# A change to a kernel

A Trainium2 kernel in raw Bass. Each change is traced through the code before it is run; then its result is given, and at the end why.

## The inputs

From the reference program:

~~~python
D_MODEL = 1024
BATCH = 1
SEQ = 256
DEPTH = 2
CHUNK = 64
Q_BLOCK = 128
CONV_DIM = D_MODEL // 2
CONV_WIDTH = 3
HG_HEADS = 4
HG_DK = 128
HG_DV = (D_MODEL // 2) // HG_HEADS
HG_FDIM = HG_HEADS * HG_DK
HG_WIDTH = HG_HEADS * HG_DV
SB_HEADS = 16
SB_HEAD_DIM = D_MODEL // SB_HEADS
SB_WIDTH = SB_HEADS * SB_HEAD_DIM
D_FF = 4 * D_MODEL
N_EVEN = (DEPTH + 1) // 2
N_ODD = DEPTH // 2
AB_IN = 3 * CONV_DIM + 2 * HG_FDIM + 2 * HG_WIDTH
AB_MIX = CONV_DIM + HG_WIDTH
AB_SPLITS = [CONV_DIM, 2 * CONV_DIM, 3 * CONV_DIM,
             3 * CONV_DIM + HG_FDIM, 3 * CONV_DIM + 2 * HG_FDIM,
             3 * CONV_DIM + 2 * HG_FDIM + HG_WIDTH]
EPS = 1e-6
SSM_GROUP = 16
N_GROUPS = D_MODEL // SSM_GROUP
SSM_STATE = 64
N_HEADS = 16
HEAD_DIM = D_MODEL // N_HEADS
ATTN_DIM = N_HEADS * HEAD_DIM
D_FF_2 = 4 * D_MODEL
N_A_LAYERS = DEPTH // 2
N_B_LAYERS = DEPTH - N_A_LAYERS
RMS_EPS = 1e-6
DT_MIN = 1e-3
DT_MAX = 1e-1
_drawn_inputs = setup_inputs
def setup_inputs(seed=0):
    out = dict(first_inputs(seed))
    for name, value in second_inputs(seed + 1).items():
        if name != "x":
            out[name + "_2"] = value
    return out
def setup_inputs(seed=0):
    import zlib
    import numpy as np
    out = dict(_drawn_inputs(seed))
    spreads = {}
    factors = {'norm_mix': 4.422,
     'norm_mlp': 20.273,
     'hg_norm': 64.0,
     'lb_logits': 6.332,
     'q_norm': 200.0,
     'k_norm': 200.0,
     'mix_norm_2': 60.011,
     'ssm_log_dt_2': 27.096,
     'ssm_a_re_2': 64.0,
     'ssm_a_im_2': 24.896,
     'ssm_b_re_2': 36.504,
     'ssm_b_im_2': 34.632,
     'ssm_c_re_2': 35.336,
     'ssm_c_im_2': 35.848,
     'kv_norm_2': 57.532,
     'mlp_norm_2': 31.239,
     'w_qkv': 5.119,
     'w_out_c': 5.06,
     'b_f_2': 7.678}
    for name, (base, spread) in spreads.items():
        noise = np.random.default_rng([zlib.crc32(name.encode()), seed]).standard_normal(out[name].shape)
        drawn = base * np.exp(spread * noise) if base else spread * noise
        out[name] = __import__('jax').numpy.asarray(drawn.astype(out[name].dtype))
    for name, factor in factors.items():
        out[name] = (out[name] * factor).astype(out[name].dtype)
    return out
~~~

## The kernel

This version passes the check below. Parts that the changes do not touch are left out, as marked.

~~~python
from contextlib import ExitStack
import numpy as np
import concourse.bass as bass
from concourse import mybir
F32 = mybir.dt.float32
F32R = mybir.dt.float32r
I32 = mybir.dt.int32
ALU = mybir.AluOpType
ACT = mybir.ActivationFunctionType
AX = mybir.AxisListType
P = 128
D = 1024
S = 256
KT = D // P
# ... lines 15 to 19 left out
START_GROUPS = 4
ADA_COLS = 7 * 512 + P
# ... lines 22 to 24 left out
HD = D // HEADS
ARENA = 24576
GROUPS = 64
GC = 16
# ... lines 29 to 47 left out
class Signal:
# ... lines 49 to 51 left out
    def mark(self, *key):
        self.n += 1
        self.table[(self.name,) + key] = self.n
        return self.sem, 1
    def at(self, *key):
        return self.sem, self.table.get((self.name,) + key, 1)
    def last(self):
        return self.sem, self.n
# ... lines 60 to 65 left out
def write(nc, p, out, table):
    ctx = ExitStack()
    with ctx:
        pe, vec, act, pool, sp = nc.tensor, nc.vector, nc.scalar, nc.gpsimd, nc.sync
# ... lines 70 to 73 left out
        def signal(name):
            return Signal(nc, ctx, table, name)
# ... lines 76 to 84 left out
        ada_rows = sb("ada_rows", [P, 4, P])
        cpad = sb("c_padded", [P, KT, 32])
        mod = sb("mod", [P, 2 * UNITS])
        ident = sb("ident", [P, P])
        ones = sb("ones", [P, P])
# ... lines 90 to 93 left out
        one = sb("one", [P, 1])
# ... lines 95 to 99 left out
        arena = sb("arena", [P, ARENA])
# ... lines 101 to 106 left out
        PS = ctx.enter_context(nc.psum_tensor("PS", [P, 4096], F32))
# ... lines 108 to 115 left out
        def carve(*sizes):
            o, got = 0, []
            for n in sizes:
                got.append(arena[:, o:o + n])
# ... lines 120 to 127 left out
        consts = signal("consts_ready")
        pool_step = signal("gpsimd_step")
        w_lo = signal("w_lo_ready")
        vec_mod = signal("modulation_ready")
        vec_norm = signal("vector_norm_step")
        vec_out = signal("vector_evacuated")
        vec_mlp = signal("vector_mlp_step")
        vec_mix = signal("vector_mixer_step")
        w_hi = signal("w_hi_ready")
        act_norm = signal("scalar_norm_step")
        ada_row = signal("ada_rows_copied")
        act_out = signal("scalar_evacuated")
        act_mlp = signal("scalar_mlp_step")
        act_mix = signal("scalar_mixer_step")
# ... lines 142 to 147 stand in the diff
        sgn, nsgn = small[:, 40:41], small[:, 41:42]
        u0, vt0 = carve(24 * S, NB * 512)
        u0 = u0.rearrange("p (m t) -> p m t", m=24)
        vt0 = vt0.rearrange("p (b n) -> p b n", b=NB)
        u1, vt1, work1 = carve(16 * S, NB * D, ARENA - 16 * S - NB * D)
        qk1 = u1.rearrange("p (m t) -> p m t", m=16)
        vt1 = vt1.rearrange("p (b n) -> p b n", b=NB)
        xn = arena[:, 20480:20480 + KT * S].rearrange("p (k t) -> p k t", k=KT)
# ... lines 156 to 158 left out
        squares0 = arena[:, 0:KT * S].rearrange("p (k t) -> p k t", k=KT)
        masks = [arena[:, ARENA - 1024 + n * P:ARENA - 1024 + (n + 1) * P] for n in range(8)]
        adaf = ada[:].rearrange("p s n -> p (s n)")
        squares_ssm = adaf[:, 2048:4096].rearrange("p (k t) -> p k t", k=KT)
        def pool_constants():
# ... lines 164 to 167 left out
            pool.memset(ones[:], 1.0 / D)
            pool.memset(ones_h[:], 1.0 / P)
            pool.memset(eps[:], EPS)
            pool.memset(one[:], 1.0)
            pool.memset(halfpi[:], float(np.pi / 2)).then_inc(*pool_step.mark())
            pool.wait_ge(*pool_step.last())
# ... lines 174 to 177 left out
            pool.wait_ge(*pool_step.last())
            pool.affine_select(out=jt[:], in_=jt[:], compare_op=ALU.not_equal, fill=1.0, base=64,
                               pattern=[[-1, P]], channel_multiplier=1).then_inc(*pool_step.mark())
            pool.wait_ge(*pool_step.last())
            pool.memset(blk[0:64, 0:64], 1.0 / HD).then_inc(*pool_step.mark())
            pool.wait_ge(*pool_step.last())
            pool.memset(blk[64:128, 64:128], 1.0 / HD).then_inc(*consts.mark())
            pool.wait_ge(*consts.last())
        def pool_masks():
            pool.memset(arena[:, ARENA - 1024:ARENA], 0.0).then_inc(*pool_step.mark())
            for lev in range(7):
                c = 2 ** lev
                view = masks[lev].rearrange("p (n a c) -> p n a c", a=2, c=c)
                pool.wait_ge(*pool_step.last())
                pool.memset(view[:, :, 1, :], 1.0).then_inc(*pool_step.mark())
            for lev in range(7):
# ... lines 194 to 196 left out
                pool.wait_ge(*pool_step.last())
# ... lines 198 to 200 left out
                pool.wait_ge(*pool_step.last())
# ... lines 202 to 204 left out
            pool.wait_ge(*consts.last())
            pool.tensor_copy(masks[7], ident[:]).then_inc(*pool_step.mark("masks"))
        xa_flat = xa[:].rearrange("p k t -> p (k t)")
        def ada_slot(g, kh):
            if g < START_GROUPS:
                n = 2 * g + kh
                return arena[:, 2048 * (n + 1):2048 * (n + 2)], ada_here[3 + n], 1
            n = 2 * (g - START_GROUPS) + kh
            if g >= 18:
                o = 10240 + n % 3 * 2048
                return arena[:, o:o + 2048], ada_here[n % 3], n // 3 + 1
            t = xa_flat if n % 3 == 2 else adaf[:, (n % 3) * 2048:(n % 3 + 1) * 2048]
            return t, ada_here[n % 3], n // 3 + 1
        def ada_load(queue, n):
            g, kh = START_GROUPS + n // 2, n % 2
            t, here, _ = ada_slot(g, kh)
            src = p["ada"][4 * g:4 * g + 4, :, kh * 512:(kh + 1) * 512].rearrange("a p n -> p a n")
            queue.dma_start(t.rearrange("p (a n) -> p a n", a=4), src).then_inc(here, 16)
        def pe_group(g, row_bank=7):
            if g >= START_GROUPS + 1:
                pe.wait_ge(*ada_row.at(g - 1))
            for kh in range(2):
                t, here, n = ada_slot(g, kh)
                t = t.rearrange("p (a k n) -> p a k n", a=4, k=4)
                pe.wait_ge(here, 16 * n)
                for k in range(4):
                    for a in range(4):
                        m = pe.matmul(PS[32 * a:32 * a + 32, row_bank * 512:row_bank * 512 + P],
                                      cpad[:, 4 * kh + k, :], t[:, a, k, :], start=kh == 0 and k == 0,
                                      stop=kh == 1 and k == 3, skip_group_check=True, tile_position=(0, 32 * a))
                m.then_inc(*ada_read.mark(2 * (g - START_GROUPS) + kh))
        def act_rows(g, row_bank=7):
            act.wait_ge(*ada_read.at(2 * (g - START_GROUPS) + 1))
            if g >= 4:
                act.wait_ge(*ada_col.at(g - 4))
            act.activation(ada_rows[:, g % 4, :], bank(row_bank, P), ACT.Copy).then_inc(*ada_row.mark(g))
            for n in (2 * (g - START_GROUPS) + 3, 2 * (g - START_GROUPS) + 4):
                if g >= START_GROUPS and n < 40:
                    ada_load(act, n)
        def pe_columns(g, at=ADA_COLS):
# ... lines 245 to 250 stand in the diff
                              ALU.add).then_inc(*vec_mod.mark(a1))
            vec.wait_ge(*vec_mod.last())
        def vec_gain(j, g, scale_cols):
            vec.scalar_tensor_tensor(gain[:], scale_cols, 1.0, g, ALU.add, ALU.mult).then_inc(
                *vec_norm.mark(j, "gain"))
            vec.wait_ge(*vec_norm.last())
        def act_prep(q):
            s = q % 2
# ... lines 259 to 271 left out
        def pe_up(q, o_of, token_major=False, wide=False, first=None, apart=False, norm=None, free=False):
# ... lines 273 to 276 left out
            def product(t, w, a, k, start, stop):
                c = slice(t * P, (t + 1) * P)
                if token_major:
                    return pe.matmul(o_of(t), a[:, k, c], w[:, k, :], start=start, stop=stop,
                                     skip_group_check=True)
                return pe.matmul(o_of(t), w[:, k, c], a[:, k, :], start=start, stop=stop, skip_group_check=True)
            if first is not None:
# ... lines 284 to 291 left out
                if norm is not None:
# ... lines 293 to 298 left out
                if norm is not None:
# ... lines 300 to 316 left out
        def pe_gemm(q0, n, evacuated, token_major=False, first=None, norm=None, after=None, free=False,
                    banks=None):
            for i in range(n):
# ... lines 320 to 324 left out
                if after is not None and i in after:
                    after[i]()
        def act_copies(q0, n, dst, token_major=False, scale=None, before_last=None):
            for i in range(n):
                q = q0 + i
                act_prep(q + 1)
                if i == n - 1 and before_last is not None:
                    before_last()
                act.wait_ge(*w_used.at(q))
                if scale is not None:
# ... lines 335 to 341 left out
        def vec_scaled(q0, n, dst, scale=None, before=None, after=None, b=0):
            for i in range(n):
                q = q0 + i
                vec_prep(q + 1)
                if before is not None and i in before:
# ... lines 347 to 349 left out
                if scale is None:
# ... lines 351 to 354 left out
                if after is not None and i in after:
                    after[i]()
        def vec_residual(q0, j, gate, g):
            for i in range(4):
# ... lines 359 to 363 left out
                for t in range(2):
                    tile = 2 * i + t
                    c = gate[:, tile:tile + 1] if gate is not None else one[:]
                    vec.scalar_tensor_tensor(x[:, tile, :], bank(q % 2)[:, t * S:(t + 1) * S], c,
                                             x[:, tile, :], ALU.mult, ALU.add).then_inc(
# ... lines 369 to 371 left out
        def act_residual(q0, j, g, n=4, between=None):
            per = KT // n
            for i in range(n):
                act_prep(q0 + i + 1)
                if between is not None and i in between:
                    between[i]()
# ... lines 378 to 397 left out
        def act_tile_hi(j, k, g, behind=None):
            act.wait_ge(*vec_norm.at(j, "x", k))
            if behind is not None:
# ... lines 401 to 425 left out
        def pe_strips(j):
            b = SUM_BANK[j] * 512
            for k in range(KT):
                a = k % 4
                pe.wait_ge(*act_norm.at(j, "sq", k))
                m = pe.matmul(PS[32 * a:32 * a + 32, b:b + S], ones[:, 0:32], SQUARES[j][:, k, :], start=k < 4,
                              stop=k >= 4, skip_group_check=True, tile_position=(0, 32 * a))
            m.then_inc(*pe_norm.mark(j, "strips"))
        def act_part(j):
            b = SUM_BANK[j] * 512
            act.wait_ge(*pe_norm.at(j, "strips"))
            act.activation(rstd[:], PS[:, b:b + S], ACT.Copy).then_inc(*act_norm.mark(j, "part"))
        def pe_sum(j):
            b = SUM_BANK[j] * 512 + S
            pe.wait_ge(*act_norm.at(j, "part"))
# ... lines 441 to 446 left out
        def vec_rstd(j):
            vec.wait_ge(*act_norm.at(j, "root"))
            vec.reciprocal(rstd[:], rstd[:]).then_inc(*vec_norm.mark(j, "rstd"))
            vec.wait_ge(*vec_norm.last())
# ... lines 451 to 463 left out
        def up_bank(l, c, t):
            if l < 2:
                return (6 if c == 1 else 4) + t, 0
            return 4 + c % 2, t * S
        def shift_out(c):
            return small[:, 44 + 2 * (c % 2):46 + 2 * (c % 2)]
        def up_view(l, c):
            b = up_bank(l, c, 0)[0] * 512
# ... lines 472 to 478 stand in the diff
                    pe.wait_ge(*act_mlp.at(l, 0 if c == 2 else c - 1, "relu"))
                elif l >= 2 and c >= 2:
                    pe.wait_ge(*vec_mlp.at(l, c - 2, "evacuated"))
                width = S + 2 if l < 2 else S
                def out_of(t):
                    b, o = up_bank(l, c, t)
                    return PS[:, b * 512 + o:b * 512 + o + width]
                pe_up(q, out_of, wide=l < 2, first=None if c else split_of(j), apart=l < 2,
                      norm=None if c else j)
            def down(q, c):
# ... lines 489 to 491 left out
                if c == MLP_CHUNKS - 1:
                    pe.wait_ge(*vec_mlp.at(l, c, "lo"))
                    pe.wait_ge(*w_lo.at(q, 1))
                    for n in range(KT):
                        for kk in range(2):
                            for w, a in ((wh, ah), (wh, al), (wl, ah)):
                                m = pe.matmul(PS[:, n * S:(n + 1) * S], w[:, kk, n * P:(n + 1) * P],
                                              a[:, kk * S:(kk + 1) * S], start=False,
                                              stop=kk == 1 and w is wl, skip_group_check=True)
# ... lines 501 to 505 left out
                for i, (w, a) in enumerate(((wh, ah), (wh, al), (wl, ah))):
                    pe.wait_ge(*(act_mlp.at(l, c, "hi"), vec_mlp.at(l, c, "lo"), w_lo.at(q, 0))[i])
                    for kk in range(2):
# ... lines 509 to 512 left out
                        for n in range(KT):
                            m = pe.matmul(PS[:, n * S:(n + 1) * S], w[:, kk, n * P:(n + 1) * P],
                                          a[:, kk * S:(kk + 1) * S],
                                          start=c == 0 and kk == 0 and n % 2 == 0 and i == 0, stop=False,
                                          skip_group_check=True)
                m.then_inc(*w_used.mark(q))
            if l < 2:
                pe.wait_ge(*vec_norm.at(j, "shift lo"))
            up(q0, 0)
            for c in range(MLP_CHUNKS):
# ... lines 523 to 535 stand in the diff
                if l < 2:
                    for t in range(2):
                        a = act_a[:, t * S:(t + 1) * S]
                        m = act.activation(a, a, ACT.Relu, bias=shift_out(c)[:, t:t + 1])
                    m.then_inc(*act_mlp.mark(l, c, "relu"))
                    act.wait_ge(*act_mlp.last())
                act.activation(act_a[:], act_a[:], ACT.Square).then_inc(*act_mlp.mark(l, c, "squared"))
            def split(c, q_before):
                act.wait_ge(*w_used.at(q_before))
                act.wait_ge(*act_mlp.at(l, c, "squared"))
                act.activation(ah[:], act_a[:], ACT.Copy).then_inc(*act_mlp.mark(l, c, "hi"))
            act_prep(q0 + 1)
            act_part(j)
            act_root(j)
            square(0)
            for c in range(MLP_CHUNKS - 1):
# ... lines 552 to 565 stand in the diff
            split(MLP_CHUNKS - 1, q - 1)
            if q + 1 < TOTAL:
                act_prep(q + 1)
        def vec_mlp_program(l, j, between=None):
            q0 = MLP_AT[l]
            a2 = act_a[:].rearrange("p (a t) -> p a t", a=2)
            def evacuate(q, c):
                vec.wait_ge(*w_used.at(q))
                if c:
                    vec.wait_ge(*vec_mlp.at(l, c - 1, "lo"))
                if l < 2:
                    b = up_bank(l, c, 0)[0] * 512 + S
                    vec.tensor_copy(shift_out(c), PS[:, b:b + 513:512])
                    m = vec.tensor_tensor(a2, up_view(l, c), rstd2, ALU.mult)
                else:
                    m = vec.scalar_tensor_tensor(a2, up_view(l, c), 0.0, rstd2, ALU.max, ALU.mult)
                m.then_inc(*vec_mlp.mark(l, c, "evacuated"))
            def split(c):
                vec.wait_ge(*act_mlp.at(l, c, "hi"))
                vec.tensor_tensor(al[:], act_a[:], ah[:].bitcast(F32), ALU.subtract).then_inc(
                    *vec_mlp.mark(l, c, "lo"))
            vec_prep(q0 + 1)
            vec_rstd(j)
            evacuate(q0, 0)
            for c in range(MLP_CHUNKS - 1):
                q = q0 + 2 * c + 1
                split(c)
                vec_prep(q + 1)
                if between is not None:
                    between(c, 0)
                evacuate(q, c + 1)
                vec_prep(q + 2)
                if between is not None:
                    between(c, 1)
            q = q0 + 2 * MLP_CHUNKS - 1
            split(MLP_CHUNKS - 1)
            if q + 1 < TOTAL:
                vec_prep(q + 1)
        def vec_mlp_end(l, j, gate, g=None):
            for n in range(KT + 2):
# ... lines 606 to 609 left out
                if n < KT:
                    vec.scalar_tensor_tensor(x[:, n, :], PS[:, n * S:(n + 1) * S],
                                             gate[:, n:n + 1] if gate is not None else one[:],
                                             x[:, n, :], ALU.mult, ALU.add).then_inc(*vec_norm.mark(j, "x", n))
                if n >= 2 and g is not None:
# ... lines 615 to 620 left out
        pre, suf, ql, kl, kk_, sc0, sc1, y_, t1, ql2, kl2, p_, cv, t0 = [
            arena[:, HG0 + n * 1024:HG0 + (n + 1) * 1024] for n in range(14)]
# ... lines 623 to 668 left out
        def pe_mixer0():
            for i in range(14):
# ... lines 671 to 674 left out
                if i - 1 in MIX0_GROUPS:
                    pe_columns(MIX0_GROUPS[i - 1])
                if i in MIX0_LEVELS:
                    pe_hgrn_level(MIX0_LEVELS[i])
                if i in MIX0_GROUPS:
                    pe_group(MIX0_GROUPS[i])
            pe_group(8)
            pe.wait_ge(*vec_mix.at("hgrn scores"))
            for h in range(HG_HEADS):
                o_h = PS[:, 2048 + h * S:2048 + (h + 1) * S]
                pe.matmul(o_h, vt0[:, 0, h * P:(h + 1) * P], sc0h[:, h, :], start=True, stop=False,
                          skip_group_check=True)
                pe.matmul(o_h[:, P:S], vt0[:, 1, h * P:(h + 1) * P], sc1h[:, h, :], start=False, stop=True,
                          skip_group_check=True).then_inc(*pe_mix.mark("hgrn out", h))
            pe_columns(8)
            for h in range(HG_HEADS):
                pe.wait_ge(*act_mix.at("hgrn squares", h))
                m = pe.matmul(PS[32 * h:32 * h + 32, 1024:1024 + S], ones_h[:, 0:32], heads(ql)[:, h, :],
                              start=True, stop=True, skip_group_check=True, tile_position=(0, 32 * h))
            m.then_inc(*pe_mix.mark("hgrn sums"))
            pe_group(9)
# ... lines 696 to 700 left out
            pe_columns(9)
        def hgrn_spread(h):
            return bank((2, 3, 6, 4)[h], S)
        def act_mixer0():
            for i in range(14):
# ... lines 706 to 712 left out
                if i in MIX0_GROUPS:
                    act_rows(MIX0_GROUPS[i])
# ... lines 715 to 722 left out
            act_rows(8)
# ... lines 724 to 733 left out
            act_rows(9)
# ... lines 735 to 737 left out
        def vec_hgrn_bounds():
            def settle():
                vec.wait_ge(*vec_mix.last())
# ... lines 741 to 750 left out
            vec.tensor_tensor(tmp, ex[:, 0:4], ex[:, 4:8], ALU.add).then_inc(*vec_mix.mark())
            settle()
            vec.tensor_tensor(tmp, tmp, ex[:, 8:12], ALU.add).then_inc(*vec_mix.mark())
# ... lines 754 to 758 left out
            vec.tensor_scalar(oml, lb, -1.0, 1.0, ALU.mult, ALU.add).then_inc(*vec_mix.mark("hgrn bounds"))
        def vec_mixer0():
            lb, oml = small[:, 16:20], small[:, 20:24]
            def settle():
                vec.wait_ge(*vec_mix.last())
            def forget():
                vec.wait_ge(*act_out.at(1))
                vec.wait_ge(*vec_mix.at("hgrn bounds"))
                for h in range(HG_HEADS):
                    vec.tensor_scalar(heads(pre)[:, h, :], hf[:, h, :], oml[:, h:h + 1], lb[:, h:h + 1],
                                      ALU.mult, ALU.add).then_inc(*vec_mix.mark())
                settle()
                vec.tensor_scalar(kk_, pre, -1.0, 1.0, ALU.mult, ALU.add).then_inc(*vec_mix.mark("hgrn keys"))
# ... lines 772 to 803 left out
            def conv_sum():
                for sh, tap, d in ((1, 1, t1), (2, 0, t0)):
                    vec.wait_ge(*act_mix.at("conv tap", tap))
                    settle()
                    vec.tensor_tensor(heads(cv)[:, :, sh:S], heads(cv)[:, :, sh:S], heads(d)[:, :, 0:S - sh],
                                      ALU.add).then_inc(*vec_mix.mark())
# ... lines 810 to 849 left out
                                         ALU.mult, ALU.mult).then_inc(*vec_mix.mark("hgrn weighted", h))
            vec.wait_ge(*act_mix.at("hgrn root"))
            vec.reciprocal(kl[:, 0:S], kl[:, 0:S]).then_inc(*vec_mix.mark("hgrn rstd"))
            for h in range(HG_HEADS):
                vec.wait_ge(*pe_mix.at("hgrn spread", h))
                vec.tensor_tensor(heads(y_)[:, h, :], heads(y_)[:, h, :], hgrn_spread(h), ALU.mult).then_inc(
                    *vec_mix.mark("hgrn y", 4 + h))
            for m in range(4, 8):
# ... lines 858 to 864 stand in the diff
            return (4 + 2 * (i % 2) + t) * 512
        def qkv_view(i):
            if i >= 8:
                return bank(4 + i % 2).rearrange("p (a n) -> p a n", a=2)
            return PS[:, 2048 + i % 2 * 1024:2048 + (i % 2 + 1) * 1024].rearrange("p (a n) -> p a n", a=2)[:, :, 0:S]
        STRIPS_AT = {2: 0, 4: 1, 6: 2, 8: 3}
        ROOT_AT = {3: 0, 5: 1, 7: 2, 9: 3}
        RSTD_AT = {4: 0, 8: 1, 9: 2, 10: 3}
# ... lines 873 to 878 left out
        def pe_head_strips(n):
            if n:
                pe.wait_ge(*act_mix.at("stick root", n - 1))
            for a in range(4):
                pe.wait_ge(*act_mix.at("stick squares", 2 * n + a // 2))
                m = pe.matmul(head_sums(n)[32 * a:32 * a + 32, :], blk[:, 0:P:4],
                              head_sq[n % 2][:, a * S:(a + 1) * S], start=True, stop=True, skip_group_check=True,
                              tile_position=(0, 32 * a))
            m.then_inc(*pe_mix.mark("stick sums", n))
        def pe_head_spread(n):
# ... lines 889 to 891 left out
            for a in (0, 2, 1, 3):
                if a == 1:
                    pe.wait_ge(*pe_mix.at("stick spread", n, 0))
                m = pe.matmul(PS[:, a * S:(a + 1) * S], half_heads[32 * a:32 * a + 32, :],
                              head_rs[n][32 * a:32 * a + 32, :], start=True, stop=True, skip_group_check=True,
# ... lines 897 to 899 left out
        def pe_qkv():
            pe.wait_ge(*vec_norm.at(2, "shift lo"))
            for i in range(12):
# ... lines 903 to 916 left out
                if i - 1 in QKV_GROUPS:
                    pe_columns(QKV_GROUPS[i - 1])
                if i in QKV_GROUPS:
                    pe_group(QKV_GROUPS[i])
        def act_qkv(shift):
            for i in range(12):
# ... lines 923 to 958 left out
                if i in QKV_GROUPS:
                    act_rows(QKV_GROUPS[i])
# ... lines 961 to 971 left out
        def vec_qkv(g, shift):
            def settle():
                vec.wait_ge(*vec_mix.last())
            for i in range(12):
# ... lines 976 to 981 left out
                if i == 2:
                    front, back = small[:, 50:51], small[:, 51:52]
                    vec.tensor_reduce(front, ident[:].rearrange("p (n a c) -> p n a c", n=4, a=2)[:, :, 0, :], AX.XY,
                                      ALU.add).then_inc(*vec_mix.mark())
                    settle()
                    vec.tensor_scalar(back, front, -1.0, 1.0, ALU.mult, ALU.add).then_inc(*vec_mix.mark())
                    settle()
                    for c, ind in ((0, front), (64, back)):
                        vec.tensor_scalar(half_heads[:, c:c + 64], ones[:, 0:64], ind, float(D // 16), ALU.mult,
                                          ALU.mult).then_inc(*vec_mix.mark())
                if i == 7:
                    for k in range(KT):
                        vec.wait_ge(*act_norm.at(2, "hi in full", k))
                        vec.scalar_tensor_tensor(hl[:, k, :], xn[:, k, :], shift[:, k:k + 1],
                                                 hh[:, k, :].bitcast(F32), ALU.add, ALU.subtract).then_inc(
# ... lines 997 to 1014 left out
        bt = [arena[:, WA + n * W:WA + (n + 1) * W] for n in range(4)]
        om = [arena[:, WA + (4 + n) * W:WA + (5 + n) * W] for n in range(4)]
        late = arena[:, WA + 8 * W:WA + 9 * W]
        mask_f, half_heads = [arena[:, WA + 9 * W + n * P:WA + 9 * W + (n + 1) * P] for n in range(2)]
        prs = [arena[:, WB + n * (W + 2):WB + (n + 1) * (W + 2)] for n in range(2)]
        swt = [arena[:, WB + 800 + n * W:WB + 800 + (n + 1) * W] for n in range(4)]
        head_rs = [arena[:, WB + 2400 + n * S:WB + 2400 + (n + 1) * S] for n in range(4)]
        head_sq = [arena[:, 22528 + n * 1024:23552 + n * 1024] for n in range(2)]
        def pe_pair_out(name, pr, wt, vt):
            for b in range(NB):
                for n in range(2):
# ... lines 1026 to 1030 left out
                    m = pe.matmul(o, vt[:, b, h * HD:(h + 1) * HD], w[:, S:W] if b else w[:, 0:S], start=b == 0,
                                  stop=b == 1, skip_group_check=True, tile_position=(0, HD * n))
# ... lines 1033 to 1042 left out
        def pool_stick():
            pool.wait_ge(*vec_norm.at(2, "x", 0))
            pool.memset(mask_f, -1e30).then_inc(*pool_step.mark())
            pool.wait_ge(*pool_step.last())
# ... lines 1047 to 1050 left out
        def pe_stick(side):
            lower, later = ah[:, 0:P], ah[:, P:S].unsqueeze(1).to_broadcast([P, 2, P])
            def scores(pr):
# ... lines 1054 to 1056 left out
                for c, w, b in ((0, P, 0), (P, S, 1)):
                    for n in range(2):
                        if pr and c == 0:
                            pe.wait_ge(*act_mix.at("stick om", 2 * pr - 2 + n))
                        rows = slice(HD * n, HD * n + HD)
                        pe.matmul(bank(n)[:, c:c + w], qk1[rows, pr, b * P:(b + 1) * P], qk1[rows, 8 + pr, 0:w],
                                  start=c == 0, stop=False, skip_group_check=True)
                for n in range(2):
                    pe.matmul(diagonal(bank(n)), lower, later, start=False, stop=True,
                              skip_group_check=True).then_inc(*pe_mix.mark("stick scores", 2 * pr + n))
# ... lines 1067 to 1111 left out
        def vec_stick(side):
            def settle():
                vec.wait_ge(*vec_mix.last())
# ... lines 1115 to 1143 left out
        to_out, toep, to_state = [arena[:, n * 8192:(n + 1) * 8192] for n in range(3)]
        bs, bsw, b_bar, jb_bar = [arena[:, 10240 + n * 1024:11264 + n * 1024] for n in range(4)]
# ... lines 1146 to 1154 left out
        def act_ssm_load_weights():
            w0 = GROUPS * 3
            act.wait_ge(*vec_mod.at(96))
            act.dma_start(arena[:, 10240:12288], p["ssm_in"][:, w0:w0 + 2048]).then_inc(ssm_here, 16)
# ... lines 1159 to 1162 left out
        def act_ssm_rotations():
# ... lines 1164 to 1167 left out
            act.wait_ge(*act_mix.last())
            act.activation(co, co, ACT.Sin, scale=-1.0, bias=halfpi[:]).then_inc(*act_mix.mark("ssm rotation"))
        def vec_ssm_angles():
# ... lines 1171 to 1180 left out
            vec.wait_ge(*vec_mix.last())
            vec.tensor_tensor(den, den, tt, ALU.add).then_inc(*vec_mix.mark())
            vec.tensor_scalar(rn, th, 1.0 / TWO_PI, ROUND, ALU.mult, ALU.add).then_inc(*vec_mix.mark())
            vec.wait_ge(*vec_mix.last())
            vec.tensor_scalar(rn, rn, -ROUND, None, ALU.add).then_inc(*vec_mix.mark())
            vec.reciprocal(den, den).then_inc(*vec_mix.mark())
            for part in (PI_A, PI_B, PI_C):
                vec.wait_ge(*vec_mix.last())
                vec.scalar_tensor_tensor(th, rn, -part, th, ALU.mult, ALU.add).then_inc(*vec_mix.mark())
            vec.wait_ge(*vec_mix.last())
# ... lines 1191 to 1193 left out
        def pool_settle():
            pool.wait_ge(*pool_step.last())
        def pool_inputs_to_states():
# ... lines 1197 to 1203 left out
            def cmul(o_r, o_i, a_r, a_i, b_r, b_i):
# ... lines 1205 to 1211 left out
                gtt(o_i, o_i, tu, ALU.add).then_inc(*pool_step.mark())
# ... lines 1213 to 1217 left out
            pool.tensor_scalar(nr, lr, -1.0, None, ALU.add).then_inc(*pool_step.mark())
# ... lines 1219 to 1224 left out
            gtt(wr, wr, tt, ALU.add)
# ... lines 1226 to 1230 left out
        def vec_table(n):
# ... lines 1232 to 1238 left out
            vec.wait_ge(*vec_mix.last())
            i, part = (n - 8) % 24 // 3, (n - 8) % 3
# ... lines 1241 to 1248 left out
            elif n == 4:
                summed(b_bar, prod, ALU.add)
# ... lines 1251 to 1256 left out
            elif n < 32 and part == 0:
                times(prod, jb_bar, powi[7 - i])
            elif n < 32 and part == 1:
                vec.tensor_tensor(gic(to_state)[:, :, i, :], gc(b_bar), wide(powr[7 - i]), ALU.mult).then_inc(
                    *vec_mix.mark("table", n))
            elif n < 32:
                vec.tensor_tensor(gic(to_state)[:, :, i, :], gic(to_state)[:, :, i, :], gc(prod), ALU.add).then_inc(
                    *vec_mix.mark("table", n))
            elif part == 0:
                vec.tensor_tensor(gic(to_out)[:, :, i, :], gc(cs), wide(powr[i + 1]), ALU.mult).then_inc(
                    *vec_mix.mark("table", n))
            elif part == 1:
# ... lines 1269 to 1279 left out
        def pe_ssm_taps(c):
            if c == 8:
                pe.wait_ge(*vec_mix.at("table", 31))
            if c in (8, 9):
                for n in range(8 * (c - 8), 8 * (c - 7)):
                    if n % 4 == 0 and c == 9:
                        pe.wait_ge(*act_mix.at("ssm taps", n // 4 - 2))
                    for a in range(4):
                        g = 4 * n + a
                        o = (6 + n // 4 % 2) * 512 + n % 4 * P
                        m = pe.matmul(PS[32 * a:32 * a + 32, o:o + P], xa_flat[:, g * GC:g * GC + 32],
                                      to_state[:, g * P:(g + 1) * P], start=True, stop=True, skip_group_check=True,
                                      tile_position=(0, 32 * a))
                    if n % 4 == 3:
                        m.then_inc(*pe_mix.mark("ssm tap rows", n // 4))
                for b in (2 * (c - 8), 2 * (c - 8) + 1):
                    pe.wait_ge(*act_mix.at("ssm tap rows", b))
# ... lines 1297 to 1311 left out
        def act_ssm_taps(c):
            if c in (8, 9):
                for b in (2 * (c - 8), 2 * (c - 8) + 1):
                    act.wait_ge(*pe_mix.at("ssm tap rows", b))
                    if c == 9:
                        act.wait_ge(*pe_mix.at("ssm taps", b - 2))
                    act.activation(tap_rows[:, b % 2 * 512:b % 2 * 512 + 512], bank(6 + b % 2), ACT.Copy).then_inc(
                        *act_mix.mark("ssm tap rows", b))
# ... lines 1320 to 1329 left out
        def pool_ssm_toeplitz():
# ... lines 1331 to 1335 left out
            for i in range(TAPS - 1):
                rows = (i + 1) * GC
                pool_settle()
                pool.dma_start(tap_rows[0:rows, :], taps[P - rows:P, :]).then_inc(shift_here, 16)
                pool.wait_ge(shift_here, 16 * (i + 1))
                pool.tensor_copy(gic(toep)[0:rows, :, i, :], gc(tap_rows)[0:rows]).then_inc(
# ... lines 1342 to 1345 left out
        sbuf2 = [act_a[:], ada_rows[:].rearrange("p s n -> p (s n)")]
# ... lines 1347 to 1357 left out
        def pe_ssm():
# ... lines 1359 to 1378 left out
            def chunk_products(key, h, a, left, right, o, start):
                for w in range(4):
                    for q in range(4):
                        g = (4 * h + q) * 8 + 4 * a + w
                        m = pe.matmul(PS[32 * q:32 * q + NJ, o + w * P:o + (w + 1) * P],
                                      left[:, g * NJ:(g + 1) * NJ], right[:, g * P:(g + 1) * P],
                                      start=start and w == 0, stop=True, skip_group_check=True,
# ... lines 1386 to 1445 left out
        def act_ssm():
# ... lines 1447 to 1469 left out
            for kt in range(KT):
                act.wait_ge(*vec_mix.at("ssm y", kt))
                act.activation(yt[kt % 2], yt[kt % 2], ACT.Gelu_apprx_tanh).then_inc(*act_mix.mark("gelu", kt))
                act.wait_ge(*act_mix.last())
                act.activation(hh[:, kt, :], yt[kt % 2], ACT.Copy).then_inc(*act_mix.mark("ssm hi", kt))
        def vec_ssm():
            vec.wait_ge(*vec_norm.last())
            vec.wait_ge(*pool_step.at("toeplitz"))
            def settle():
                vec.wait_ge(*vec_mix.last())
# ... lines 1480 to 1498 left out
            for lev, (d, first) in enumerate(scan_steps):
# ... lines 1500 to 1507 left out
                vec.tensor_tensor(dst, dst, tmp, ALU.add).then_inc(*vec_mix.mark())
# ... lines 1509 to 1516 left out
                vec.tensor_tensor(dst, dst, tmp, ALU.add).then_inc(*vec_mix.mark("ssm scan", lev))
# ... lines 1518 to 1520 left out
            for kt in range(KT + 1):
                if kt < KT:
# ... lines 1523 to 1526 left out
                    vec.scalar_tensor_tensor(
# ... lines 1528 to 1530 left out
                        ALU.mult, ALU.add).then_inc(*vec_mix.mark("ssm y", kt))
# ... lines 1532 to 1548 left out
        def vec_glu(j, g):
            for i in range(KT):
# ... lines 1551 to 1555 left out
                vec.wait_ge(*vec_out.last())
                vec.tensor_tensor(x[:, i, :], x[:, i, :], yt[q % 2], ALU.add).then_inc(
# ... lines 1558 to 1583 left out
        def act_gates():
# ... lines 1585 to 1588 left out
            act.wait_ge(*act_mix.last())
            act.activation(fa, fz, ACT.Abs).then_inc(*act_mix.mark())
            act.wait_ge(*act_mix.last())
            act.activation(fa, fa, ACT.Exp, scale=-1.0).then_inc(*act_mix.mark())
            act.wait_ge(*act_mix.last())
            act.activation(fa, fa, ACT.Ln, bias=one[0:16, :]).then_inc(*act_mix.mark("gates"))
# ... lines 1595 to 1602 left out
        def vec_gates():
            def settle():
                vec.wait_ge(*vec_mix.last())
# ... lines 1606 to 1610 left out
            vec.tensor_tensor_scan(cum, fa, fz, 0.0, ALU.mult, ALU.add).then_inc(*vec_mix.mark())
# ... lines 1612 to 1624 left out
        def pool_fox():
            pool.memset(later, -1e30).then_inc(*pool_step.mark())
            pool.wait_ge(*pool_step.last())
# ... lines 1628 to 1636 left out
        def pe_fox():
# ... lines 1638 to 1641 left out
            def scores(pr):
# ... lines 1643 to 1646 left out
                for c, w, b in blocks:
                    for n in range(2):
                        rows = slice(HD * n, HD * n + HD)
                        pe.matmul(fox_bank(2 * pr + n)[:, c:c + w], qk2[rows, pr, b * P:(b + 1) * P],
                                  qk2[rows, 8 + pr, 0:w], start=c == 0, stop=False, skip_group_check=True)
                for c, w, b in blocks:
                    for n in range(2):
                        h, rows = 2 * pr + n, slice(HD * n, HD * n + 48)
                        pe.matmul(fox_bank(h)[:, c:c + w], f_parts[rows, b * P:(b + 1) * P],
                                  f_sel[rows, h:h + 1].to_broadcast([48, w]), start=False, stop=False,
                                  skip_group_check=True)
                    for n in range(2):
                        h, rows = 2 * pr + n, slice(HD * n, HD * n + 48)
                        pe.matmul(fox_bank(h)[:, c:c + w], f_sel[rows, 16 + h:17 + h].to_broadcast([48, P]),
                                  f_parts[rows, 0:w], start=False, stop=False, skip_group_check=True)
                for n in range(2):
                    h = 2 * pr + n
                    pe.matmul(diagonal(fox_bank(h)), ah[:, 0:P], ah[:, P:S].unsqueeze(1).to_broadcast([P, 2, P]),
                              start=False, stop=True, skip_group_check=True).then_inc(*pe_mix.mark("fox scores", h))
# ... lines 1666 to 1708 left out
        def vec_fox():
# ... lines 1710 to 1719 left out
            for step in range(KT + 3):
                if 1 <= step <= KT:
                    for h in (2 * step - 2, 2 * step - 1):
# ... lines 1723 to 1725 left out
                        vec.wait_ge(*vec_mix.last())
# ... lines 1727 to 1733 left out
        def pe_first_norm():
            for k in range(0, KT, 2):
# ... lines 1736 to 1739 left out
                for t in (k, k + 1):
                    m = pe.matmul(PS[:, 7 * 512:7 * 512 + S], ones[:], squares0[:, t, :], start=t == 0,
# ... lines 1742 to 1755 left out
        def vec_first_norm():
# ... lines 1757 to 1761 left out
            vec.wait_ge(*vec_norm.last())
# ... lines 1763 to 1766 left out
        def vec_first_modulated():
            for t in range(KT):
                vec.tensor_scalar(squares0[:, t, :], xa[:, t, :], gain[:, t:t + 1], mod[:, t:t + 1],
                                  ALU.mult, ALU.add).then_inc(*vec_norm.mark(0, "modulated", t))
# ... lines 1771 to 1788 left out
        def sync_program():
            sp.dma_start(par["c"], p["params"][:, 0:KT]).then_inc(par_here, 16)
            groups = {2: (0, 1), 4: (2,)}
            for g in range(START_GROUPS):
                for kh in range(2):
                    ada_load(sp, 2 * (g - START_GROUPS) + kh)
                if g % 2:
                    sync_weights(g // 2)
            for q in range(2, TOTAL):
                sync_weights(q)
                for n in groups.get(q, ()):
                    if n == 2:
                        sp.wait_ge(*vec_norm.at(0, "lo", KT - 2))
                    ada_load(sp, n)
        def gpsimd_program():
# ... lines 1804 to 1809 stand in the diff
            pool_gates()
            pool_fox()
        def scalar_program():
            act.dma_start(ptile[:, KT:], p["params"][:, KT:]).then_inc(par2_here, 16)
            act.dma_start(x[:], p["x"]).then_inc(x_here, 16)
            act.wait_ge(par_here, 16)
            act.activation(small[:, 8:16], par["c"], ACT.Sigmoid).then_inc(*act_mix.mark("c"))
            act.wait_ge(par2_here, 16)
            act.wait_ge(x_here, 16)
            act.wait_ge(*consts.at())
            act_first_norm()
            act.wait_ge(*vec_mix.at("hgrn logits"))
            act.activation(hg_ex, hg_ex, ACT.Exp).then_inc(*act_mix.mark("hgrn exp"))
            for g in range(START_GROUPS):
                act_rows(g, 2 + g)
                if g % 2 == 0 and g:
                    act_prep(0)
            act_first_modulated()
            act_mixer0()
# ... lines 1829 to 1835 stand in the diff
            act_qkv(SHIFTS[2])
            act_stick({c: (lambda g=g: act_rows(g, 4)) for c, g in STICK_GROUPS.items()})
# ... lines 1838 to 1844 stand in the diff
            act_glu()
            act_mlp_program(2, 5)
            act_mlp_end(6, NORMS[6])
            act_gate_weights()
            act_prep(Q_K2 + 1)
            act_part(6)
            act_root(6)
            act_prep(Q_K2 + 2)
# ... lines 1853 to 1861 left out
            act_mlp_program(3, 7)
# ... lines 1863 to 1867 left out
        def vector_program():
            vec.memset(hh_wide[:, :, S:S + 2].bitcast(F32), 0.0)
            vec.memset(hl_wide[:, :, S:S + 2].bitcast(F32), 0.0)
            vec.memset(cpad[:], 0.0).then_inc(*vec_mod.mark())
            vec.wait_ge(par_here, 16)
            vec.wait_ge(*act_mix.at("c"))
            vec.wait_ge(*vec_mod.last())
            vec.tensor_tensor(cpad[:, :, 0], small[:, 8:16], par["c"], ALU.mult).then_inc(*vec_mod.mark("c"))
            vec.wait_ge(x_here, 16)
            vec_first_norm()
            vec.wait_ge(par2_here, 16)
            vec_hgrn_bounds()
            vec_prep(0)
            vec_mod_add(0, 16)
            vec_gain(0, par["norm_mix"][:, 0:KT], mod[:, 8:16])
            vec_first_modulated()
            vec_mixer0()
            vec_mod_add(16, 40)
            vec_gain(1, par["norm_mlp"][:, 0:KT], mod[:, 32:40])
            vec_shift_lo(1, SHIFTS[1])
            vec_residual(Q_OUT0, 1, gate1, NORMS[1])
            vec_mlp_program(0, 1)
            vec_mod_add(40, 72)
            vec_gain(2, par["norm_mix"][:, KT:2 * KT], mod[:, UNITS + 8:UNITS + 16])
            vec_shift_lo(2, SHIFTS[2])
            vec_mlp_end(0, 2, gate2, NORMS[2])
            vec_qkv(NORMS[2], SHIFTS[2])
            vec_stick({0: lambda: vec_mod_add(72, 80), 8: lambda: vec_mod_add(80, 96, 5 * 512)})
            vec_gain(3, par["norm_mlp"][:, KT:2 * KT], mod[:, UNITS + 32:UNITS + 40])
            vec_shift_lo(3, SHIFTS[3])
            vec_residual(Q_OUT1, 3, gate1b, NORMS[3])
            vec_mlp_program(1, 3, between=vec_ssm_tables)
            vec.wait_ge(*pool_step.at("toeplitz"))
# ... lines 1901 to 1904 left out
            vec_mlp_program(2, 5)
# ... lines 1906 to 1914 left out
            vec_mlp_program(3, 7)
            vec_mlp_end(3, 8, None)
            vec_full(8, NORMS[8])
        def tensor_program():
            pe.wait_ge(*consts.at())
            pe_first_norm()
            pe.wait_ge(*vec_mod.at("c"))
            for g in range(START_GROUPS):
                pe_group(g, 2 + g)
                if g:
                    pe_columns(g - 1)
            pe_columns(START_GROUPS - 1)
# ... lines 1927 to 1933 stand in the diff
            pe_gemm(Q_OUT1, 4, added(3, Q_OUT1), first=mixed_of("stick"), free=True)
            pe_mlp(1, 3, between=pe_ssm_taps)
            pe_full(4)
            pe_ssm()
            pe_gemm(Q_GLU, 8, vec_out.at, free=True, banks=lambda q: half_bank(q, 6),
                    first=(lambda k: act_mix.at("ssm hi", k), lambda k: vec_mix.at("ssm lo", k)))
            pe_mlp(2, 5)
            pe_gemm(Q_K2, 4, vec_out.at, first=split_of(6), norm=6, after={1: pe_gates},
# ... lines 1942 to 1946 left out
            pe_mlp(3, 7)
# ... lines 1948 to 2013 left out
~~~

## The check

Each version is built for the chip and then run in the instruction-level simulator with its race detector on. The run must end, and the outputs must be finite and agree with the reference within bounds. A version can fail by a data race, a semaphore race, a deadlock, NaN or inf, wrong values, a read of memory that it has not written, or a refusal by the build. The simulator fills memory that was never written with NaN and refuses most reads of bytes that still belong to an earlier tile.

## Change 1, to the kernel above

~~~diff
--- before.py
+++ after.py
@@ -142,6 +142,7 @@
         w_used = signal("w_used")
         ada_read = signal("ada_stage_read")
         ada_col = signal("ada_columns")
+        ada_sum = signal("ada_half_summed")
         pe_norm = signal("tensor_norm_sum")
         h_free = signal("split_tile_used")
         pe_mix = signal("tensor_mixer_step")
@@ -245,6 +246,43 @@
             pe.wait_ge(*ada_row.at(g))
             pe.matmul(PS[:, at + 4 * g:at + 4 * g + 4], ada_rows[:, g % 4, :], ident[:, 0:97:32],
                       start=True, stop=True, skip_group_check=True).then_inc(*ada_col.mark(g))
+        def ada_total(g):
+            return ada_rows[:].rearrange("p a n -> p (a n)") if g % 2 else arena[:, 0:512]
+        def pool_ada_add(g, k):
+            kh = k // 4
+            t, here, n = ada_slot(g, kh)
+            rows = t.rearrange("p (a k n) -> p a k n", a=4, k=4)[:, :, k % 4, :]
+            total = ada_total(g).rearrange("p (a n) -> p a n", a=4)
+            c_k = cpad[:, k, 0:1]
+            if k % 4 == 0:
+                pool.wait_ge(here, 16 * n)
+            if k == 0:
+                pool.wait_ge(*ada_col.at(max(g - 2, 9)))
+                m = pool.tensor_scalar(total, rows, c_k, None, ALU.mult)
+            else:
+                pool.wait_ge(*ada_sum.last())
+                m = pool.scalar_tensor_tensor(total, rows, c_k, total, ALU.mult, ALU.add)
+            m.then_inc(*(ada_sum.mark(2 * (g - START_GROUPS) + kh) if k % 4 == 3 else ada_sum.mark()))
+        def pool_ada():
+            pool.wait_ge(*vec_mod.at("c"))
+            for g in MLP0_GROUPS:
+                for k in range(KT):
+                    pool_ada_add(g, k)
+        def pe_total_columns(g, at=ADA_COLS):
+            pe.wait_ge(*ada_sum.at(2 * (g - START_GROUPS) + 1))
+            for a in range(4):
+                m = pe.matmul(PS[:, at + 4 * g + a:at + 4 * g + a + 1], ada_total(g)[:, a * P:(a + 1) * P],
+                              ones[:, 0:1], start=True, stop=True, skip_group_check=True)
+            m.then_inc(*ada_col.mark(g))
+        def act_ada_loads(c):
+            for half in range(16):
+                if (4 * half + 3) * 28 // 64 // 2 == c - 1:
+                    act.wait_ge(*ada_sum.at(12 + half))
+                    ada_load(act, 15 + half)
+        def pe_totals(c):
+            for g in MLP0_GROUPS:
+                if (8 * (g - 10) + 7) * 28 // 64 // 2 == c - 1:
+                    pe_total_columns(g)
         def vec_mod_add(a0, a1, at=ADA_COLS):
             vec.wait_ge(*ada_col.at(a1 // 4 - 1))
             vec.tensor_tensor(mod[:, a0:a1], PS[:, at + a0:at + a1], par["ada_b"][:, a0:a1],
@@ -472,7 +510,7 @@
             if l < 2:
                 return PS[:, b:b + 1024].rearrange("p (a n) -> p a n", a=2)[:, :, 0:S]
             return PS[:, b:b + 512].rearrange("p (a n) -> p a n", a=2)
-        def pe_mlp(l, j, groups=None, between=None):
+        def pe_mlp(l, j, between=None):
             q0 = MLP_AT[l]
             def up(q, c):
                 if l < 2 and c >= 2:
@@ -523,13 +561,9 @@
                 if c + 1 < MLP_CHUNKS:
                     up(q0 + 2 * c + 1, c + 1)
                 down(q0 + 2 * c + 2 if c + 1 < MLP_CHUNKS else q0 + 2 * c + 1, c)
-                if groups is not None and c - 1 in groups:
-                    pe_columns(groups[c - 1])
-                if groups is not None and c in groups:
-                    pe_group(groups[c])
                 if between is not None:
                     between(c)
-        def act_mlp_program(l, j, groups=None, between=None):
+        def act_mlp_program(l, j, between=None, early=False):
             q0 = MLP_AT[l]
             def square(c):
                 act.wait_ge(*vec_mlp.at(l, c, "evacuated"))
@@ -552,14 +586,12 @@
                 q = q0 + 2 * c + 1
                 split(c, q - 1)
                 act_prep(q + 1)
-                if between is not None:
+                if early:
                     act_prep(q + 2)
                     square(c + 1)
                 else:
                     square(c + 1)
                     act_prep(q + 2)
-                if groups is not None and c in groups:
-                    act_rows(groups[c])
                 if between is not None:
                     between(c)
             q = q0 + 2 * MLP_CHUNKS - 1
@@ -858,7 +890,7 @@
                 vec.wait_ge(*act_mix.at("hgrn hi", m))
                 vec.tensor_tensor(hl[:, m, :], heads(y_)[:, m - 4, :], hh[:, m, :].bitcast(F32),
                                   ALU.subtract).then_inc(*vec_mix.mark("hgrn lo", m))
-        MLP0_GROUPS = {1: 10, 3: 11, 5: 12, 7: 13, 9: 14, 11: 15, 12: 16, 13: 17}
+        MLP0_GROUPS = range(10, 18)
         QKV_GROUPS = {9: 18, 10: 19}
         STICK_GROUPS = {0: 20, 2: 21, 4: 22, 6: 23}
         def qkv_bank(i, t):
@@ -1804,6 +1836,7 @@
             pool_constants()
             pool_hgrn()
             pool_masks()
+            pool_ada()
             pool_stick()
             pool_inputs_to_states()
             pool_ssm_toeplitz()
@@ -1829,7 +1862,7 @@
             act.wait_ge(*vec_norm.at(1, "gain"))
             act_shift_hi(1, SHIFTS[1])
             act_residual(Q_OUT0, 1, NORMS[1])
-            act_mlp_program(0, 1, groups=MLP0_GROUPS)
+            act_mlp_program(0, 1, between=act_ada_loads)
             act.wait_ge(*vec_norm.at(2, "gain"))
             act_shift_hi(2, SHIFTS[2])
             act_mlp_end(2, NORMS[2])
@@ -1838,7 +1871,7 @@
             act.wait_ge(*vec_norm.at(3, "gain"))
             act_shift_hi(3, SHIFTS[3])
             act_residual(Q_OUT1, 3, NORMS[3], between={0: act_ssm_load_weights})
-            act_mlp_program(1, 3, between=act_ssm_taps)
+            act_mlp_program(1, 3, between=act_ssm_taps, early=True)
             act.wait_ge(*pool_step.at("toeplitz"))
             act_full(4)
             act_ssm()
@@ -1927,7 +1960,7 @@
             pe_mixer0()
             pe_gemm(Q_OUT0, 4, added(1, Q_OUT0),
                     first=(lambda k: act_mix.at("hgrn hi", k), lambda k: vec_mix.at("hgrn lo", k)), free=True)
-            pe_mlp(0, 1, groups=MLP0_GROUPS)
+            pe_mlp(0, 1, between=pe_totals)
             pe_qkv()
             pe_stick({c: (lambda g=g: pe_group(g, 4)) for c, g in STICK_GROUPS.items()}
                      | {c + 1: (lambda g=g: pe_columns(g, 5 * 512)) for c, g in STICK_GROUPS.items()})
~~~

### Trace

1. The diff, hunk by hunk.
- Hunk 1 adds the signal `ada_sum`.
- Hunk 2 adds `ada_total` (odd g: `ada_rows`, even g: `arena[:, 0:512]`), `pool_ada_add`/`pool_ada` (GpSimd multiply-add over the ada slots), `pe_total_columns` (four one-column matmuls into `PS[:, at+4g+a]` against `ones[:, 0:1]`), `act_ada_loads` and `pe_totals`.
- Hunks 3 and 4 remove `pe_group`/`pe_columns` from `pe_mlp` and add the flag `early`.
- Hunk 5 removes `act_rows` from `act_mlp_program`; `early` now selects the order.
- Hunk 6 makes `MLP0_GROUPS` `range(10, 18)`.
- Hunk 7 puts `pool_ada()` between `pool_masks()` and `pool_stick()`.
- Hunks 8 to 10 pass `act_ada_loads`, `early=True` and `pe_totals`.

2. Slots and load counts. For g = 10..17, n = 2(g-4)+kh = 12..27. The slot is n % 3 (`adaf[:, 0:2048]`, `adaf[:, 2048:4096]`, `xa_flat`), and the wait is 16·(n//3+1). Are all loads still issued? `act_rows(8)` loads 11, 12 and `act_rows(9)` loads 13, 14. `act_ada_loads` loads 15+half for half 0..15. The index (4·half+3)·28//64//2 gives: half 0: 1//2 = 0; half 1: 3//2 = 1; half 8: 15//2 = 7; half 15: 27//2 = 13. So c runs 1..14, inside `range(MLP_CHUNKS - 1)` if there are 16 chunks (4096/256); the constant itself is left out. Loads 15..30 equal the old 2(g-4)+3, +4 for g = 10..17. Load 15+half follows `ada_sum.at(12 + half)`, the mark after the last read of n = 12+half, whose slot it reuses. The counts close.

3. Loads 28..30 go to `arena[:, 10240 + n % 3 * 2048]`, at halves 13..15, as late as in the old code or later. They share `ada_here[n % 3]` with 25..27, which the pool has already consumed by `ada_sum.at(25..27)`. No two DMAs are in flight on one semaphore.

4. Pool self-ordering. k = 1..7 wait on `ada_sum.last()`, the previous mark. k = 0 waits on `ada_col.at(max(g - 2, 9))`: g = 10, 11 wait for column step 9; g = 12 for 10; g = 17 for 15. `ada_total(g)` was last read by `pe_total_columns(g-2)`, whose last matmul carries `ada_col.mark(g-2)`. The Trainium skill, "TensorE: Matmul & The Clock Gate", states that matmuls end in program order, so that mark covers all four. For g = 11, `ada_rows` was last read by `pe_columns(9)`, also covered.

5. Is `arena[:, 0:512]` free at g = 10? It lies in `u0` (tiles 0 and 1) and `squares0`. The wait that bears on it is `ada_col.at(9)`, marked at the end of `pe_mixer0`. Before it PE has waited for "hgrn scores" and "hgrn squares". Which `u0` tiles `vec_mixer0` reads, and when, is left out (lines 623-668, 772-803, 810-849), and so is `SQUARES[j]`. A race here is possible but not shown.

6. Deadlock? `pe_totals`: (8(g-10)+7)·28//64//2 gives g = 10: 1 (c = 2); g = 11: 3; g = 17: 13 (c = 14). PE at c = 2 needs sums 12, 13, loaded before the MLP. Group 11 at c = 4 needs n = 14, 15; load 15 is issued at act c = 1. Group 17 at c = 14 needs n = 27, which is half 12: 51·28//64 = 22, c = 12. Act at c = 12 waits for sum 24 (g = 16), which needs `ada_col.at(14)`: 39·28//64 = 17, PE c = 9. Act at c = 14 waits for sum 27, which needs `ada_col.at(15)` at PE c = 11. Every wait points backwards; no cycle.

7. Waits lost with the removed blocks. `act_rows(18)` waits on `ada_col.at(14)`, then writes `ada_rows[:, 2, :]`, read by `pe_total_columns(17)`. It also waits on `ada_read` of `pe_group(18)`, which is later on PE than those matmuls, so the read has ended. `pe_group(18)` waits on `ada_row.at(17)`, no longer marked; `at` returns the default 1, already met. It guarded the copy out of row bank 7, and the last such copy, `act_rows(9)`, was awaited in `pe_columns(9)`. Closed.

8. PSUM. Columns are 7·512+128+4g+a = 3752..3783, bank 7, one column each with `start=True`, nothing accumulated. Bank 7 also holds `up_bank` for c = 1 (6+t); its evacuation precedes "lo" of chunk 1, which `down` awaits before `between(2)`. `vec_mod_add(40, 72)` waits on `ada_col.at(17)`, the last mark. No collision.

9. Values. The old path contracts over the partition dimension: out[m, n] = Σ_k Σ_p cpad[p, k, m]·t[p, a, k, n], row m = 0 being the result, then picks it with `ident[:, 0:97:32]`, factor 1. The new path forms total[p, a, n] = Σ_k c[p, k]·t[p, a, k, n] and then out[n] = Σ_p total[p, a·128+n]·ones[p, 0]. Does `ones` hold 1? `pool.memset(ones[:], 1.0 / D)` says 1/1024. `vec_qkv` agrees: it multiplies `ones[:, 0:64]` by `float(D // 16)` = 64 to obtain 1/16. The tile holding 1.0 is `one`. So columns 40..71 of `mod` get c·W/1024 + `ada_b` in place of c·W + `ada_b`. These feed `gate2`-range columns 40..47, `SHIFTS[2]`, and `mod[:, UNITS + 8:UNITS + 16]` in `vec_gain(2, …)`. The values stay finite and are wrong on every schedule, unless the ada weights are negligible; their scale is left out.

10. Operand legality on GpSimd. All pool operands are SBUF fp32, start at partition 0, and have shape [128, 4, 128]. `pool.tensor_scalar` with a pointer scalar is an ordinary elementwise operation. `pool.scalar_tensor_tensor` is new: every printed use of that instruction is on `vec`, and the complex multiply on pool is written as separate `gtt` products and adds through a temporary `tu`. The Trainium skill, "GPSIMD Engine Reference", lists DMA, memset, copy, `tensor_tensor`, reduce and iota for this engine and does not say whether the three-operand form exists there. A refusal at build cannot be shown from the printed lines, and cannot be excluded.

11. `cpad[:, k, 0:1]` is written by the vector engine with `vec_mod.mark("c")`, and `pool_ada` waits on it first. `early=True` keeps layer 1's order; layer 0 has `early` false, the old order for `between is None`. `pool_stick` waits on `vec_norm.at(2, "x", 0)`, after `pool_ada` ends.

12. Weighing. A build refusal of `pool.scalar_tensor_tensor` would come first in time but rests on builder behaviour not shown. A race on `arena[:, 0:512]` would come next but rests on unseen lines. The factor 1/1024 from `ones[:, 0:1]` is printed, certain on every schedule, and finite. The forecast is that the run ends and the outputs differ from the reference beyond the bounds.

Verdict before the run: it gives wrong values (chance of passing: 3 in 100).

### Result

The version was refused by the build.

~~~text
ValueError: I-516: Engine Pool is invalid for TensorScalarPtr instruction. Must be DVE. A scalar_tensor_tensor runs only on the Vector engine (DVE), and the compiler refuses the program. Use nc.vector.scalar_tensor_tensor
  line 1983, in write: gpsimd_program()
  line 1839, in gpsimd_program: pool_ada()
  line 270, in pool_ada: pool_ada_add(g, k)
  line 264, in pool_ada_add: m = pool.scalar_tensor_tensor(total, rows, c_k, total, ALU.mult, ALU.add)
~~~

## Trying a fix

Step 10 left this open. Message I-516 refuses Engine Pool for `scalar_tensor_tensor`, which runs only on the Vector engine. Its line 264 is the new `else` branch of `pool_ada_add`, first reached at g = 10, k = 1; the `tensor_scalar` at k = 0 had been accepted. The repair keeps the sum on GpSimd as two instructions: a scaling and an add, with a wait between. Scaling `rows` in place needs no further buffer, since each 128-column piece is read once and a reload waits for the sum's mark. Step 9's fault also needs mending: `ones` holds 1/1024, `one` holds 1.0. For step 5, waiting for `vec_norm.at(1, "rstd")` likely puts the first write of `arena[:, 0:512]` behind its earlier readers.

~~~diff
--- before.py
+++ after.py
@@ -261,9 +261,11 @@
                 m = pool.tensor_scalar(total, rows, c_k, None, ALU.mult)
             else:
+                pool.tensor_scalar(rows, rows, c_k, None, ALU.mult).then_inc(*ada_sum.mark())
                 pool.wait_ge(*ada_sum.last())
-                m = pool.scalar_tensor_tensor(total, rows, c_k, total, ALU.mult, ALU.add)
+                m = pool.tensor_tensor(total, total, rows, ALU.add)
             m.then_inc(*(ada_sum.mark(2 * (g - START_GROUPS) + kh) if k % 4 == 3 else ada_sum.mark()))
         def pool_ada():
             pool.wait_ge(*vec_mod.at("c"))
+            pool.wait_ge(*vec_norm.at(1, "rstd"))
             for g in MLP0_GROUPS:
                 for k in range(KT):
@@ -273,5 +275,5 @@
             for a in range(4):
                 m = pe.matmul(PS[:, at + 4 * g + a:at + 4 * g + a + 1], ada_total(g)[:, a * P:(a + 1) * P],
-                              ones[:, 0:1], start=True, stop=True, skip_group_check=True)
+                              one[:], start=True, stop=True, skip_group_check=True)
             m.then_inc(*ada_col.mark(g))
         def act_ada_loads(c):
~~~

Both pool instructions are elementwise forms, and the wait between them covers the scaled rows and the previous total. The keyed marks still follow the last read of each slot, so the reloads stay ordered. The later start closes no cycle: `vec_rstd(1)` precedes every wait for a sum. `one[:]` restores the factor 1. What remains is a left-out user of `arena[:, 0:512]` or of a slot during the first MLP. Chance of passing: 77 in 100.

The patched version passed the check.

The run confirms that the check accepts the `tensor_scalar` and `tensor_tensor` pair on GpSimd and the contraction against `one[:]`; the patched version was not run on a chip. The patch cures the fault. The wait on `vec_norm.at(1, "rstd")` guesses at left-out lines and no run tested it alone. It holds all of `pool_ada` back until `vec_rstd(1)`, and whether the earlier readers of `arena[:, 0:512]` need it cannot be told from the printed lines.

## Why change 1 failed

The rule comes from the build message: `scalar_tensor_tensor` is an instruction of the Vector engine alone. Before the change these lines were safe because the multiply and the sum over k ran as matmuls in `pe_group`, and every printed `scalar_tensor_tensor` was issued on `vec`. The wrong factor of step 9 and the possible race of step 5 were never run, because the refusal came first.

On a chip. The build refuses this version, so no program exists and nothing reaches a chip.

The trace in hindsight. Step 10 reached the refused line and left it open: "A refusal at build cannot be shown from the printed lines, and cannot be excluded." Step 12 then ranked it below the factor 1/1024, so the forecast assumed without support that GpSimd accepts the instruction. The printed code pointed the other way. The printed uses in the kernel before the change, among them `vec_gain`, `vec_residual`, `evacuate` and `vec_mlp_end`, are all on `vec`, and the pool's `cmul` includes a separate add, `gtt(o_i, o_i, tu, ALU.add)`. An instruction with no precedent on its engine meets the build before any value is computed, and it deserved first rank.

Step 10 also overstated two points: it spoke of separate `gtt` products, but only adds are printed, and it gave all pool operands the shape [128, 4, 128], but `c_k` is [128, 1]. The counts of steps 2, 3, 6 and 8 hold on recount. Step 2 was too wide in saying that load 15+half reuses the slot of n = 12+half: loads 28..30 go to `arena` and share only the semaphore, as step 3 states. Step 9's arithmetic holds, and the patched version replaces `ones[:, 0:1]` accordingly; no run shows the old factor's effect on the outputs.

To carry over. When a change places elementwise work on GpSimd, check each instruction against that engine before tracing waits or values: `scalar_tensor_tensor` builds only on the Vector engine, and that refusal comes ahead of any numerical fault.
